# A change to a kernel

A Trainium2 kernel in raw Bass. Each change is traced through the code before it is run; then its result is given, and at the end why.

## The inputs

From the reference program:

~~~python
D_MODEL = 2048
BATCH = 1
SEQ = 256
DEPTH = 1
DEC_BATCH = 8
DEC_SEQ = 8
PAST_LEN = 2048
PAGE_SIZE = 128
N_META = 16
D_CONV = D_MODEL
CONV_W = 3
D_POOL = D_MODEL // 2
POOL_WINDOWS = (2, 4, 8, 16)
N_POOL_GROUPS = len(POOL_WINDOWS)
POOL_GROUP = D_POOL // N_POOL_GROUPS
POOL_OUT_GROUP = D_MODEL // N_POOL_GROUPS
MAX_WIN = max(POOL_WINDOWS)
D_FF = ((8 * D_MODEL // 3 + 255) // 256) * 256
D_IN = 3 * D_CONV + D_POOL + 2 * D_MODEL
SPLITS = (D_CONV, 2 * D_CONV, 3 * D_CONV, 3 * D_CONV + D_POOL, 3 * D_CONV + D_POOL + D_MODEL)
EPS = 1e-6
kernel_name = "gated_conv_pool_macaron_decoder_step"
_drawn_inputs = setup_inputs
def setup_inputs(seed: int = 0) -> dict:
    key = jax.random.key(seed)
    ks = jax.random.split(key, 24)
    f32 = jnp.float32
    def nrm(k, shape, fan_in):
        return jax.random.normal(k, shape, f32) * (fan_in ** -0.5)
    def gain(k, shape):
        return 1.0 + 0.02 * jax.random.normal(k, shape, f32)
    return {
        "x_prompt": jax.random.normal(ks[0], (BATCH, SEQ, D_MODEL), f32),
        "x_sample": jax.random.normal(ks[1], (DEC_BATCH, DEC_SEQ, D_MODEL), f32),
        "state_conv": jax.random.normal(ks[2], (DEPTH, DEC_BATCH, CONV_W - 1, D_CONV), f32),
        "state_pool": jax.random.normal(ks[3], (DEPTH, DEC_BATCH, MAX_WIN - 1, D_POOL), f32),
        "meta_tokens": jax.random.normal(ks[4], (N_META, D_MODEL), f32),
        "norm_ffn1": gain(ks[5], (DEPTH, D_MODEL)),
        "w_ffn1_gate": nrm(ks[6], (DEPTH, D_MODEL, D_FF), D_MODEL),
        "w_ffn1_up": nrm(ks[7], (DEPTH, D_MODEL, D_FF), D_MODEL),
        "w_ffn1_down": nrm(ks[8], (DEPTH, D_FF, D_MODEL), D_FF),
        "norm_mix": gain(ks[9], (DEPTH, D_MODEL)),
        "w_in": nrm(ks[10], (DEPTH, D_MODEL, D_IN), D_MODEL),
        "conv_w": nrm(ks[11], (DEPTH, CONV_W, D_CONV), CONV_W),
        "w_conv_out": nrm(ks[12], (DEPTH, D_CONV, D_MODEL), D_CONV),
        "w_pool_group": nrm(ks[13], (DEPTH, N_POOL_GROUPS, POOL_GROUP, POOL_OUT_GROUP), POOL_GROUP),
        "pool_scale": gain(ks[14], (DEPTH, D_MODEL)),
        "w_o": nrm(ks[15], (DEPTH, D_MODEL, D_MODEL), D_MODEL),
        "norm_ffn2": gain(ks[16], (DEPTH, D_MODEL)),
        "w_ffn2_gate": nrm(ks[17], (DEPTH, D_MODEL, D_FF), D_MODEL),
        "w_ffn2_up": nrm(ks[18], (DEPTH, D_MODEL, D_FF), D_MODEL),
        "w_ffn2_down": nrm(ks[19], (DEPTH, D_FF, D_MODEL), D_FF),
        "norm_final": gain(ks[20], (D_MODEL,)),
    }
def setup_inputs(seed=0):
    import zlib
    import numpy as np
    out = dict(_drawn_inputs(seed))
    spreads = {}
    factors = {'norm_ffn1': 4.47,
     'pool_scale': 33.435,
     'norm_ffn2': 8.0,
     'norm_final': 23.596,
     'state_conv': 3.967}
    for name, (base, spread) in spreads.items():
        noise = np.random.default_rng([zlib.crc32(name.encode()), seed]).standard_normal(out[name].shape)
        drawn = base * np.exp(spread * noise) if base else spread * noise
        out[name] = __import__('jax').numpy.asarray(drawn.astype(out[name].dtype))
    for name, factor in factors.items():
        out[name] = (out[name] * factor).astype(out[name].dtype)
    return out
~~~

## The kernel

This version passes the check below. Parts that the changes do not touch are left out, as marked.

~~~python
from contextlib import ExitStack
import concourse.bass as bass
from concourse import mybir
F32 = mybir.dt.float32
F32R = mybir.dt.float32r
ALU = mybir.AluOpType
ACT = mybir.ActivationFunctionType
P = 128
D = 2048
F = 5632
KD = D // P
META, SEQ = 16, 256
SEQS, STEPS = 8, 8
SAMP = SEQS * STEPS
T = META + SEQ + SAMP
# ... lines 16 to 21 left out
CONV_PAST = 2
CV = CONV_PAST + LIVE
POOL_PAST = 15
WINDOWS = (2, 4, 8, 16)
EPS = 1e-6
CHUNK = 1024
RAW = 4
SLOTS = 4
SLOT = CHUNK + 64
PROJ = 4
SPREAD = 8
SPREAD_PLAN = ((0, 0), (1, 0), (0, 1), (1, 1), (2, 0), (2, 1), (3, 0), (3, 1))
SPREAD_ENDS = (2, 3, 5, 7)
FFN_TURNS = F // 512
FFN_CHUNKS = 4 * PROJ + SPREAD
CONV_TURNS = D // 512
CONV_CHUNKS = 6 * PROJ + SPREAD
MIX_TURNS = D // 512
MIX_CHUNKS = 4 * PROJ + SPREAD
# ... lines 41 to 47 stand in the diff
N_MIX = N_CONV + CONV_TURNS * CONV_CHUNKS
N_FFN2 = N_MIX + MIX_TURNS * MIX_CHUNKS
N_ALL = N_FFN2 + FFN_TURNS * FFN_CHUNKS
# ... lines 51 to 69 left out
G_FFN1, G_MIX, G_FFN2, G_FINAL, G_SCALE, G_CONV = 0, 16, 32, 48, 64, 80
GAINS = (G_FFN1, G_MIX, G_FFN2, G_FINAL)
SEG_C = CONV_PAST + STEPS
PBUF = CONV_PAST + SEQ + SEQS * SEG_C
SEG_Z = POOL_PAST + STEPS
ZBUF = META + SEQ + SEQS * SEG_Z
CTAIL = CONV_PAST + SEQS * CONV_PAST
ZTAIL = POOL_PAST + SAMP
# ... lines 78 to 90 left out
    def __init__(self, sem, start=0):
        self.sem, self.n, self.turns, self.per, self.first = sem, start, None, 0, 0
    def up(self, k=1):
        self.n += k
    def at(self, k=0):
        return self.n + k if self.turns is None else self.turns + (self.n + k)
    def enter(self, i, per):
        self.per, self.turns, self.first = per, i * per if per else None, self.n
# ... lines 99 to 103 left out
        self.i, self.chunks = None, 0
    def enter(self, i, chunks):
        self.i, self.chunks = i, chunks
# ... lines 107 to 113 left out
def build(nc, x_prompt, x_sample, state_conv, state_pool, meta_tokens, norm_ffn1, w_ffn1_gate,
# ... lines 115 to 117 left out
    with ExitStack() as ctx:
        def sb(name, shape, dt=F32):
            return ctx.enter_context(nc.sbuf_tensor(name, shape, dt))
        def sem(name):
            return ctx.enter_context(nc.semaphore(name))
# ... lines 123 to 127 left out
        raw = sb("raw", [P, RAW, CHUNK])
# ... lines 129 to 131 left out
        ta = sb("ta", [P, 4, T])
        tb = sb("tb", [P, 4, T])
        pbuf = sb("pbuf", [P, 4, PBUF])
        ssum = sb("ssum", [P, T])
        rstd = sb("rstd", [P, T])
        tok = sb("tok", [P, 5, 3])
        warm = sb("warm", [P, 4])
        vecs_in = sb("vecs_in", [P, P])
        vecs = sb("vecs", [P, P])
# ... lines 141 to 144 left out
        ident = sb("ident", [P, P])
        ones = sb("ones", [P, P])
        bank = [ctx.enter_context(nc.psum_tensor(f"bank{b}", [P, 512], F32)) for b in range(8)]
        def x_hi(norm, k):
            at = k * ROW + XH_SHIFT[norm][k // 4]
            return xn_hi[:, at + first_of(norm):at + T]
        def x_lo(norm, k):
            at = k * ROW + XL_SHIFT[norm][k // 4]
            return xn_lo[:, at + first_of(norm):at + T]
# ... lines 154 to 159 left out
        def slot_hi(n, first=0, last=CHUNK):
            at = n % SLOTS * SLOT + w_place(n)[0]
            return w_hi[:, at + first:at + last]
        def slot_lo(n, first=0, last=CHUNK):
# ... lines 164 to 167 left out
        rows = acc_flat[:, 0:3 * D].rearrange("p (t d) -> p t d", t=3)
        squares_out = acc_flat[:, 3 * D:4 * D]
# ... lines 170 to 172 left out
        ztail_rows = acc_flat[0:ZTAIL, D:D + D // 2]
        flat_p = pbuf[:].rearrange("p a c -> p (a c)")
        zbuf = flat_p[:, 0:2 * ZBUF].rearrange("p (a c) -> p a c", a=2)
# ... lines 176 to 188 stand in the diff
        hi_done = sem("hi_done")
        lo_done = sem("lo_done")
        used = sem("used")
        ident_zero, ident_done, ones_done = sem("ident_zero"), sem("ident_done"), sem("ones_done")
        yconv_zero = sem("yconv_zero")
        turned = sem("turned")
        summed = sem("summed")
        x_copied = sem("x_copied")
        vecs_done = sem("vecs_done")
        past_done = sem("past_done")
        tok_sq = sem("tok_sq")
        diag_done = sem("diag_done")
        rstd_in = sem("rstd_in")
        sq_done = sem("sq_done")
        ssum_done = sem("ssum_done")
        root_in, root_done = sem("root_in"), sem("root_done")
        rstd_done = sem("rstd_done")
        xt_hi = sem("xt_hi")
        xn_done = sem("xn_done")
# ... lines 208 to 227 left out
        def proj_view(w, c, col):
            return w.rearrange("(k p) n -> p k n", p=P)[:, 4 * c:4 * c + 4, bass.ds(col, 256)]
        def spread_view(w, k, q):
            return w.rearrange("(k p) n -> p k n", p=P)[:, bass.ds(k, 2), 512 * q:512 * q + 512]
        block = ctx.enter_context(nc.Block())
# ... lines 233 to 275 stand in the diff
                    load(N_POOL + j, w_pool_group[0, g].rearrange("(k p) n -> p k n", p=P), 2)
                else:
                    load(N_POOL + j, proj_view(win, kind, Z0 + 256 * g), 4)
            blocks(N_CONV, CONV_TURNS, CONV_CHUNKS,
                   [(win, col) for col in (V0, C0, V0 + 256, C0 + 256, B0, B0 + 256)], w_conv_out[0])
# ... lines 281 to 283 left out
            for j in range(12):
                kg, t = j // 3, j % 3
                sp.wait_ge(rows_dve if j % 2 else rows_act, j // 2 + 1)
                dst = y_prompt[0, t * P:(t + 1) * P, :] if t < 2 else y_sample.rearrange("b s d -> (b s) d")
                sp.dma_start(dst[:, 512 * kg:512 * kg + 512],
                             rows[0:Y_ROWS[t][1], t, 512 * kg:512 * kg + 512]).then_inc(y_stored, 16)
            sp.wait_ge(y_stored, 16 * 12)
        @block.gpsimd
        def _(pool):
            pool.memset(ident[:], 0.0).then_inc(ident_zero, 1)
            pool.wait_ge(ident_zero, 1)
            pool.affine_select(out=ident[:], in_=ident[:], compare_op=ALU.not_equal, fill=1.0, base=0,
# ... lines 296 to 302 stand in the diff
            pool.dma_start(new_pool_sample[0, :, 0:POOL_PAST - STEPS, :],
                           state_pool[0, :, STEPS:POOL_PAST, :]).then_inc(tails_stored, 16)
            pool.wait_ge(tail_rows, 6)
# ... lines 306 to 314 left out
        def _(pe):
# ... lines 316 to 322 left out
            def x_of(n, half, k, first_token):
                norm = (0, 1, 1, 1, 2)[stage_of(n)]
                return half(norm, k)[:, first_token - first_of(norm):]
            def project(n, banks, first_token, norm=None, between=None):
                for c in range(PROJ):
# ... lines 328 to 335 stand in the diff
                            col = kk * 256 + t * P
                            last = three_passes(bank[b][:, 0:T - first_token], n + c, col,
                                                x_of(n, x_hi, k, first_token), x_of(n, x_lo, k, first_token),
                                                k == 0, k == KD - 1)
                    last.then_inc(used, 1)
            def spread(n, banks, width, tiles, first, last, ready):
# ... lines 342 to 344 left out
                pe.wait_ge(lo_done, ch.count(RAW + n + 1))
                for m, b in enumerate(banks):
                    for kk, k in enumerate(tiles):
                        col = kk * 512 + m * P
# ... lines 349 to 363 left out
            def loop(times, chunks, cmul, body):
# ... lines 365 to 371 left out
                for x in (hid, spr, p):
                    x.leave(times)
            def sum_squares(norm, b):
                pe.wait_ge(ssum_done, KD * norm)
                pe.matmul(bank[b][:, 0:T - first_of(norm)], ones[:], ssum[:, first_of(norm):T],
                          start=True, stop=True).then_inc(summed, 1)
# ... lines 378 to 426 stand in the diff
                pe.wait_ge(states_in, 32)
                for k in range(KD):
                    last = pe.transpose(bank[5][:, 16 * k:16 * k + 16], conv_rows[:, k * P:(k + 1) * P],
                                        ident[0:16, 0:16])
                last.then_inc(turned, 1)
                for g in range(2):
                    for k in range(4):
                        col = (4 * g + k) * P
                        last = pe.transpose(bank[6 + g][:, 120 * k:120 * k + 120], pool_rows[:, col:col + P],
                                            ident[0:120, 0:120])
                    last.then_inc(turned, 1)
            pe.wait_ge(spread_done, spr.at(-4))
            for j, (kind, a) in enumerate(POOL_PLAN):
                if kind == 0:
# ... lines 441 to 447 stand in the diff
                        pe.wait_ge(past_done, 3)
                    if a == 2:
                        pe.wait_ge(z_done, 8)
# ... lines 451 to 479 left out
            def sum_and_tails():
                sum_squares(2, 4)
                pe.wait_ge(tails_done, KD)
                for g in range(2):
                    for k in range(4):
                        last = pe.transpose(bank[2 + g][0:ZTAIL, k * P:(k + 1) * P], ztail[:, 4 * g + k, :], ident[:])
                    last.then_inc(turned, 1)
                for g in range(4):
                    if g == 3:
                        pe.wait_ge(root_in, 3)
                    for k in range(4):
# ... lines 491 to 497 stand in the diff
                    pe.wait_ge(hg_done, 4 * kg + 4)
                if j == 0:
                    pe.wait_ge(spread_done, spr.at(-4))
                if j == 4:
                    pe.wait_ge(spread_done, spr.at())
                if j == 7:
                    pe.wait_ge(ssum_done, KD * 3)
                    for t, (at, n) in enumerate(Y_ROWS):
                        last = pe.matmul(bank[7][0:n, 2 * t:2 * t + 2], ssum[:, at:at + n], ones[:, 0:2],
                                         start=True, stop=True)
                    last.then_inc(summed, 1)
                if j >= 7:
                    pe.wait_ge(rows_act if j % 2 else rows_dve, (j - 7) // 2 + 1)
                for k in range(4):
                    last = pe.transpose(bank[j % 7][0:count, k * P:(k + 1) * P],
# ... lines 513 to 515 left out
        def _(act):
            ch = Chunks()
            hid, p, gate = Tally(hid_done), Tally(p_done), Tally(gate_done)
            def split(n):
                if ch.i is None and n >= N_ALL:
                    return
                act.wait_ge(loaded[n % RAW], ch.loaded(n))
                act.wait_ge(used, ch.count(n + 1))
                act.activation(slot_hi(n), raw[:, n % RAW, :], ACT.Copy).then_inc(hi_done, 1)
            def chunk_used(n):
                act.wait_ge(used, ch.count(SLOTS + n + 1))
            def body(n0, chunks, work):
                for j in range(chunks):
# ... lines 529 to 536 stand in the diff
                    p.enter(i, cmul)
                    gate.enter(i, gates)
                    body(n0, chunks, work(i))
# ... lines 540 to 544 left out
            def hid_split(n, tiles, width, src=None):
                for t in tiles:
                    act.wait_ge(hid_done, hid.at(1))
                    hid.up()
                    x = ta[:, t, 0:width] if src is None else src[:, t % 2, 0:width]
                    act.activation(g_hi(stage_of(n), t, width), x, ACT.Copy).then_inc(hid_hi_done, 1)
# ... lines 551 to 555 left out
            def hi_of_tile(norm, gain, k):
                act.activation(x_hi(norm, k), h[:, k, first_of(norm):T], ACT.Copy,
                               scale=vecs[:, gain + k:gain + k + 1]).then_inc(xt_hi, 1)
            def square_tiles(norm, spread_before, q):
                def work(n):
                    for k in range(4 * q, 4 * q + 4):
# ... lines 562 to 565 left out
                        else:
                            act.wait_ge(sq_done, KD * 2 + k + 1)
                            act.activation(h[:, k, META:T], h[:, k, META:T], ACT.Copy,
                                           scale=vecs[:, G_FINAL + k:G_FINAL + k + 1]).then_inc(hg_done, 1)
                return work
            def root(norm, x, out):
                act.wait_ge(root_in, norm + 1)
# ... lines 573 to 596 stand in the diff
                        act.wait_ge(gate_done, gate.at(1))
                        gate.up()
                        act.activation(dst[:, t, 0:width], src[:, t, 0:width], ACT.Sigmoid).then_inc(sig_done, 1)
                return work
            def ffn(n0, first_token, next_norm, spread_before):
                width = T - first_token
                work = {
                    PROJ - 1: sigmoids(ta, tb, (0, 1), width),
                    2 * PROJ - 1: lambda n: hid_split(n, (0, 1), width),
                    3 * PROJ - 1: sigmoids(ta, tb, (2, 3), width),
                    4 * PROJ - 1: lambda n: hid_split(n, (2, 3), width),
                }
                last = dict(work)
# ... lines 610 to 623 stand in the diff
                if a:
                    act.wait_ge(hid_done, 4 * FFN_TURNS + 2 * a)
                for t in range(2):
                    last = act.activation(past_of(zbuf[:, t, META + SEQ:], SEG_Z, POOL_PAST),
                                          pool_past[:, 2 * g + t, :].rearrange("p (s c) -> p s c", s=SEQS), ACT.Copy)
                last.then_inc(z_past, 1)
            def keep_z(a, g):
                for t in range(2):
# ... lines 632 to 634 left out
                    last = act.activation(ztail[:, 2 * g + t, POOL_PAST:].rearrange("p (s c) -> p s c", s=SEQS),
                                          steps_of(zbuf[:, t, META + SEQ:], SEG_Z, POOL_PAST), ACT.Copy)
                last.then_inc(z_kept, 1)
# ... lines 638 to 653 left out
                    def work(n):
                        for t in tiles:
                            act.activation(
                                past_of(pbuf[:, t, CONV_PAST + SEQ:], SEG_C, CONV_PAST),
                                conv_past[:, bass.ds(i * 4 + t, 1), :].rearrange("p k (s c) -> p (k s) c", s=SEQS),
                                ACT.Copy).then_inc(placed, 1)
# ... lines 660 to 682 left out
                def work(n):
                    sigmoids(tb, tb, tiles, LIVE)(n)
                    hid_split(n, tiles, LIVE)
# ... lines 686 to 694 left out
            for q in range(4):
                mix_last[4 * PROJ + SPREAD_ENDS[q]] = square_tiles(2, SPREAD_MIX + KD * MIX_TURNS, q)
# ... lines 697 to 703 stand in the diff
            for g in range(6):
                tail_copy(g)
            ffn(N_FFN2, META, 3, SPREAD_FFN2 + KD)
            root(3, tok[:, 1, :], tok[:, 3, :])
            act.wait_ge(tails_stored, 16 * (4 + SEQS))
            act.wait_ge(rstd_tok, 1)
# ... lines 710 to 716 stand in the diff
        def _(dve):
            ch = Chunks()
# ... lines 719 to 721 left out
            def split(n):
                if ch.i is None and n >= N_ALL:
                    return
                dve.wait_ge(hi_done, ch.count(n + 1))
                dve.tensor_tensor(slot_lo(n), raw[:, n % RAW, :],
                                  slot_hi(n).bitcast(F32), ALU.subtract).then_inc(lo_done, 1)
            def chunk_used(n):
                dve.wait_ge(used, ch.count(SLOTS + n + 1))
            def stepped(instruction):
                instruction.then_inc(step, 1)
                stp.up()
                dve.wait_ge(step, stp.at())
# ... lines 734 to 739 left out
            def body(n0, chunks, work):
                for j in range(chunks):
# ... lines 742 to 749 stand in the diff
                        x.enter(i, k)
                    body(n0, chunks, work(i))
                ch.leave()
                for x in tallies:
                    x.leave(loops)
                if last_work is not None:
                    body(n0 + loops * chunks, chunks, last_work)
            def hid_split(n, tiles, width, src=None):
                for t in tiles:
                    dve.wait_ge(hid_hi_done, hh.at(1))
                    hh.up()
                    x = ta[:, t, 0:width] if src is None else src[:, t % 2, 0:width]
                    dve.tensor_tensor(g_lo(stage_of(n), t, width), x, g_hi(stage_of(n), t, width).bitcast(F32),
                                      ALU.subtract).then_inc(hid_lo_done, 1)
            def lo_of_tile(norm, gain, k):
                dve.wait_ge(xt_hi, KD * norm + k + 1)
                dve.scalar_tensor_tensor(out=x_lo(norm, k), in0=h[:, k, first_of(norm):T],
                                         scalar=vecs[:, gain + k:gain + k + 1],
                                         in1=x_hi(norm, k).bitcast(F32),
                                         op0=ALU.mult, op1=ALU.subtract).then_inc(xn_done, 1)
# ... lines 770 to 778 left out
            def mean(x, v):
                return dve.tensor_scalar(v, x, 1.0 / D, EPS, ALU.mult, ALU.add)
            def inverse_root(norm, v, inverse, root, out):
                dve.wait_ge(root_in, norm + 1)
                stepped(dve.reciprocal(inverse, v))
                dve.wait_ge(root_done, norm + 1)
                stepped(dve.tensor_tensor(inverse, root, inverse, ALU.mult))
                stepped(dve.scalar_tensor_tensor(out=root, in0=inverse, scalar=-0.5, in1=root,
                                                 op0=ALU.mult, op1=ALU.mult))
                return dve.scalar_tensor_tensor(out=out, in0=root, scalar=1.5, in1=inverse,
                                                op0=ALU.add, op1=ALU.mult)
            def rms_of_channels(norm, b):
                dve.wait_ge(summed, norm)
                first = first_of(norm)
                mean(bank[b][:, 0:T - first], rs[:, 0, first:T]).then_inc(root_in, 1)
                inverse_root(norm, rs[:, 0, first:T], rs[:, 1, first:T], rs[:, 2, first:T],
                             rstd[:, first:T]).then_inc(rstd_done, 1)
                dve.wait_ge(rstd_done, norm)
# ... lines 797 to 828 stand in the diff
                    def work(n):
                        chunk_used(n)
                        for t, b in zip(tiles, banks):
                            dve.tensor_tensor(ta[:, t, 0:width], bank[b][:, 0:width], rstd[:, first_token:T],
                                              ALU.mult).then_inc(gate_done, 1)
                        for t in tiles:
                            dve.wait_ge(sig_done, sig.at(1))
                            sig.up()
                            dve.tensor_tensor(ta[:, t, 0:width], ta[:, t, 0:width], tb[:, t, 0:width],
                                              ALU.mult).then_inc(step, 1)
# ... lines 839 to 845 left out
                def times_up(tiles, banks):
                    def work(n):
                        chunk_used(n)
                        dve.wait_ge(step, stp.at())
                        for t, b in zip(tiles, banks):
                            dve.tensor_tensor(ta[:, t, 0:width], ta[:, t, 0:width], bank[b][:, 0:width],
                                              ALU.mult).then_inc(hid_done, 1)
                        hid_split(n, tiles, width)
                    return work
                def add_half(q, norm=None):
                    def work(n):
                        for m in range(4 * q, 4 * q + 4):
                            spread_ready(n, m % 4)
                            out = h[:, m, first_token:T]
                            dve.scalar_tensor_tensor(out=out, in0=bank[m % 8][:, 0:width], scalar=0.5,
                                                     in1=out, op0=ALU.mult, op1=ALU.add).then_inc(spread_done, 1)
# ... lines 862 to 867 left out
                work = {
                    PROJ - 1: silu((0, 1), (0, 1)),
                    2 * PROJ - 1: times_up((0, 1), (2, 3)),
                    3 * PROJ - 1: silu((2, 3), (4, 5)),
# ... lines 872 to 881 stand in the diff
            stepped(dve.tensor_tensor(rstd_squared[:], rstd[:], rstd[:], ALU.mult))
            def pool_group(n, a, g):
                window = WINDOWS[g]
                dve.wait_ge(hid_lo_done, 4 * FFN_TURNS + 2 * a)
# ... lines 886 to 888 left out
                for t in range(2):
                    zt = bank[Z_BANKS[a][t]]
                    dve.tensor_tensor(zbuf[:, t, 0:META + SEQ], zt[:, 0:META + SEQ], rstd[:, 0:META + SEQ], ALU.mult)
                    dve.tensor_tensor(steps_of(zbuf[:, t, META + SEQ:], SEG_Z, POOL_PAST),
                                      zt[:, META + SEQ:T].rearrange("p (s c) -> p s c", s=SEQS),
                                      rstd[:, META + SEQ:T].rearrange("p (s c) -> p s c", s=SEQS),
                                      ALU.mult).then_inc(z_done, 1)
# ... lines 896 to 932 left out
                def work(n):
                    for m in range(4 * q, 4 * q + 4):
                        spread_ready(n, m % 4)
                        out = dst[:, m, first:first + LIVE]
                        dve.tensor_tensor(out, out, bank[m % 8][:, 0:LIVE], ALU.add).then_inc(spread_done, 1)
                    if norm is not None:
                        for m in range(4 * q, 4 * q + 4):
                            add_square(norm, m)
                            lo_of_tile(norm, GAINS[norm], m)
# ... lines 942 to 945 left out
                    def work(n):
                        chunk_used(n)
                        for t, b in zip(tiles, banks):
                            dve.tensor_tensor(tb[:, t, 0:CV], bank[b][:, 0:CV], rstd_squared[:, META - CONV_PAST:T],
                                              ALU.mult).then_inc(step, 1)
                            stp.up()
# ... lines 952 to 1011 left out
                    def work(n):
                        chunk_used(n)
                        scale_gates(ta, tiles, banks)
                        for t in tiles:
                            dve.wait_ge(sig_done, sig.at(1))
                            sig.up()
                            dve.tensor_tensor(ta[:, t:t + 1, 0:LIVE], ta[:, t:t + 1, 0:LIVE],
                                              yconv[:, bass.ds(i * 4 + t, 1), :], ALU.mult).then_inc(step, 1)
                            stp.up()
# ... lines 1021 to 1049 left out
            mean(bank[7][0:SAMP, 4:5], tok[0:SAMP, 1, 2:3]).then_inc(root_in, 1)
            inverse_root(3, tok[:, 1, :], tok[:, 2, :], tok[:, 3, :], tok[:, 4, :]).then_inc(rstd_tok, 1)
            dve.wait_ge(tails_stored, 16 * (4 + SEQS))
            dve.wait_ge(rstd_tok, 1)
# ... lines 1054 to 1060 stand in the diff
        'w_ffn1_up', 'w_ffn1_down', 'norm_mix', 'w_in', 'conv_w', 'w_conv_out', 'w_pool_group',
        'pool_scale', 'w_o', 'norm_ffn2', 'w_ffn2_gate', 'w_ffn2_up', 'w_ffn2_down', 'norm_final']
_OUTS = [(1, SEQ, D), (SEQS, STEPS, D), (1, 1, CONV_PAST, D), (1, 1, POOL_PAST, D // 2),
# ... lines 1064 to 1079 left out
~~~

## The check

Each version is built for the chip and then run in the instruction-level simulator with its race detector on. The run must end, and the outputs must be finite and agree with the reference within bounds. A version can fail by a data race, a semaphore race, a deadlock, NaN or inf, wrong values, a read of memory that it has not written, or a refusal by the build. The simulator fills memory that was never written with NaN and refuses most reads of bytes that still belong to an earlier tile.

## Change 1, to the kernel above

~~~diff
--- before.py
+++ after.py
@@ -41,7 +41,7 @@
 POOL_ORDER = (3, 2, 1, 0)
 POOL_CHUNKS = 4 * (PROJ + 1)
 SUM_AT = 10
-PRODUCTS_FIRST, PRODUCTS_THEN = 9, 9
+PRODUCTS_FIRST = 18
 N_FFN1 = 0
 N_POOL = N_FFN1 + FFN_TURNS * FFN_CHUNKS
 N_CONV = N_POOL + POOL_CHUNKS
@@ -176,13 +176,18 @@
         rs = flat_p[:, 0:3 * T].rearrange("p (a c) -> p a c", a=3)
         sums = [x[:].rearrange("p a c -> p (a c)")[:, 0:2 * ZBUF].rearrange("p (a c) -> p a c", a=2)
                 for x in (ta, tb)]
-        X_ROWS = ((0, P), (P, P), (2 * P, T - 2 * P))
+        T_BANKS = 6
+        x_bank = [bank[2 + k % T_BANKS] for k in range(KD)]
+        x_parts = ((0, 0, P, META), (1, 0, P, META + P), (2, 0, SAMP, META + SEQ), (2, SAMP, SAMP + META, 0))
         Y_ROWS = ((META, P), (META + P, P), (META + SEQ, SAMP))
         def steps_of(row, seg, past):
             return row.rearrange("p (s c) -> p s c", c=seg)[:, :, past:seg]
         def past_of(row, seg, past):
             return row.rearrange("p (s c) -> p s c", c=seg)[:, :, 0:past]
-        x_in = [sem(f"x_in{t}") for t in range(3)]
+        x_in = [sem(f"x_in{b}") for b in range(4)]
+        gain_in, gain_turned, gain_done = sem("gain_in"), sem("gain_turned"), sem("gain_done")
+        x_turned, x_copied_act = sem("x_turned"), sem("x_copied_act")
+        vecs_turned, rstd_kept = sem("vecs_turned"), sem("rstd_kept")
         vecs_in_done, states_in = sem("vecs_in_done"), sem("states_in")
         tok_set = sem("tok_set")
         loaded = [sem(f"loaded{s}") for s in range(RAW)]
@@ -233,43 +238,61 @@
         @block.sync
         def _(sp):
             ch = Chunks()
-            sp.dma_start(rows[0:META, 0, :], meta_tokens).then_inc(x_in[0], 16)
-            sp.dma_start(rows[META:P, 0, :], x_prompt[0, 0:P - META, :]).then_inc(x_in[0], 16)
-            sp.dma_start(rows[:, 1, :], x_prompt[0, P - META:2 * P - META, :]).then_inc(x_in[1], 16)
+            gate1 = w_ffn1_gate[0]
+            prompt_rows = x_prompt[0].rearrange("(t p) d -> p t d", p=P)
+            sample_rows = x_sample.rearrange("b s d -> (b s) d")
             flat = "l d -> (l d)"
+            def first_weights(c):
+                sp.dma_start(raw[:, c, :].rearrange("p (k n) -> p k n", k=4),
+                             gate1.rearrange("(k p) n -> p k n", p=P)[:, 4 * c:4 * c + 4, 0:256]
+                             ).then_inc(loaded[c], 16)
+            def x_columns(b):
+                cols = slice(512 * b, 512 * b + 512)
+                if b:
+                    sp.dma_start(rows[:, 0:2, cols], prompt_rows[:, :, cols]).then_inc(x_in[b], 16)
+                sp.dma_start(rows[0:SAMP, 2, cols], sample_rows[:, cols]).then_inc(x_in[b], 16)
+            first_weights(0)
+            sp.dma_start(vecs_in[0:16, :], norm_ffn1.rearrange(flat).rearrange("(k p) -> k p", p=P)
+                         ).then_inc(gain_in, 16)
+            x_columns(0)
+            for b in range(1, 4):
+                first_weights(b)
+                x_columns(b)
             for v, (src, n) in enumerate((
-                    (norm_ffn1.rearrange(flat), 16), (norm_mix.rearrange(flat), 16),
-                    (norm_ffn2.rearrange(flat), 16), (norm_final, 16),
+                    (norm_mix.rearrange(flat), 16), (norm_ffn2.rearrange(flat), 16), (norm_final, 16),
                     (pool_scale.rearrange(flat), 16), (conv_w.rearrange("l w d -> (l w d)"), 48))):
-                sp.dma_start(vecs_in[16 * v:16 * v + n, :],
+                sp.dma_start(vecs_in[16 * v + 16:16 * v + 16 + n, :],
                              src.rearrange("(k p) -> k p", p=P)).then_inc(vecs_in_done, 16)
-            sp.dma_start(rows[0:META, 2, :], x_prompt[0, 2 * P - META:SEQ, :]).then_inc(x_in[2], 16)
-            sp.dma_start(rows[META:META + SAMP, 2, :],
-                         x_sample.rearrange("b s d -> (b s) d")).then_inc(x_in[2], 16)
             def load(n, src, k_tiles, at_start=False):
                 sp.wait_ge(lo_done, ch.count(n + 1))
                 if at_start:
                     sp.sem_inc(slot_seen_free, 1)
                 sp.dma_start(raw[:, n % RAW, :].rearrange("p (k n) -> p k n", k=k_tiles),
                              src).then_inc(loaded[n % RAW], 16)
-            def blocks(n0, times, chunks, projections, spread_over):
+            def turn(n0, col, k, projections, spread_over, skip=0):
+                n = n0
+                for w, first in projections:
+                    for c in range(PROJ):
+                        if n >= n0 + skip:
+                            load(n, proj_view(w, c, col + first), 4, first + c == 0)
+                        n += 1
+                for q, half in SPREAD_PLAN:
+                    load(n, spread_view(spread_over, k + 2 * half, q), 2)
+                    n += 1
+            def blocks(n0, times, chunks, projections, spread_over, done=0):
                 assert chunks % RAW == 0
-                with sp.Fori(0, times) as i:
+                with sp.Fori(0, times - done) as i:
                     ch.enter(i, chunks)
-                    col, k = sp.snap(i * 512), sp.snap(i * 4)
-                    n = n0
-                    for w, first in projections:
-                        for c in range(PROJ):
-                            load(n, proj_view(w, c, col + first), 4, first + c == 0)
-                            n += 1
-                    for q, half in SPREAD_PLAN:
-                        load(n, spread_view(spread_over, k + 2 * half, q), 2)
-                        n += 1
+                    col, k = sp.snap(i * 512 + 512 * done), sp.snap(i * 4 + 4 * done)
+                    turn(n0 + done * chunks, col, k, projections, spread_over)
                 ch.leave()
-            def ffn(n0, gate, up, down):
-                blocks(n0, FFN_TURNS, FFN_CHUNKS, ((gate, 0), (up, 0), (gate, 256), (up, 256)), down)
+            def ffn(n0, gate, up, down, done=0):
+                projections = ((gate, 0), (up, 0), (gate, 256), (up, 256))
+                if done:
+                    turn(n0, 0, 0, projections, down, skip=RAW)
+                blocks(n0, FFN_TURNS, FFN_CHUNKS, projections, down, done)
             win = w_in[0]
-            ffn(N_FFN1, w_ffn1_gate[0], w_ffn1_up[0], w_ffn1_down[0])
+            ffn(N_FFN1, w_ffn1_gate[0], w_ffn1_up[0], w_ffn1_down[0], done=1)
             for j, (kind, a) in enumerate(POOL_PLAN):
                 g = POOL_ORDER[a]
                 if kind == "map":
@@ -296,7 +319,8 @@
                                pattern=[[-1, P]], channel_multiplier=1).then_inc(ident_done, 1)
             pool.memset(ones[:], 1.0).then_inc(ones_done, 1)
             pool.wait_ge(tok_sq, 3)
-            pool.wait_ge(x_copied, 12)
+            pool.wait_ge(x_copied, 8)
+            pool.wait_ge(x_copied_act, 8)
             pool.dma_start(conv_rows, state_conv.rearrange("l b w d -> (l b w) d")).then_inc(states_in, 16)
             pool.dma_start(pool_rows, state_pool.rearrange("l b w d -> (l b w) d")).then_inc(states_in, 16)
             pool.memset(yconv, 0.0).then_inc(yconv_zero, 1)
@@ -328,8 +352,8 @@
                     pe.wait_ge(lo_done, ch.count(RAW + n + c + 1))
                     for kk in range(4):
                         k = 4 * c + kk
-                        if between is not None and k == between[0]:
-                            between[1]()
+                        if between is not None and k in between:
+                            between[k]()
                         if norm is not None:
                             pe.wait_ge(xn_done, KD * norm + k + 1)
                         for t, b in enumerate(banks):
@@ -378,49 +402,56 @@
             def keep_busy(products):
                 for _ in range(products):
                     pe.matmul(bank[7][:, 0:P], ident[:], ident[:], start=True, stop=True)
+            def turn_x(b):
+                pe.wait_ge(x_in[b], 48 if b == 0 else 32)
+                for k in range(4 * b, 4 * b + 4):
+                    if k >= T_BANKS:
+                        old = k - T_BANKS
+                        pe.wait_ge(xn_done, old + 1)
+                        if old % 4 < 2:
+                            pe.wait_ge(x_copied, old // 4 * 2 + old % 4 + 1)
+                        else:
+                            pe.wait_ge(x_copied_act, old // 4 * 2 + old % 4 - 1)
+                    for t, a, z, at in x_parts:
+                        last = pe.transpose(x_bank[k][:, at:at + z - a], rows[a:z, t, k * P:k * P + P], ident[a:z, a:z])
+                    last.then_inc(x_turned, 1)
+            def spread_rstd():
+                pe.wait_ge(vecs_in_done, 16 * 5)
+                pe.transpose(bank[7][:, 0:P], vecs_in[:], ident[:]).then_inc(vecs_turned, 1)
+                pe.wait_ge(ones_done, 1)
+                pe.wait_ge(diag_done, 3)
+                for t, a, z, at in x_parts:
+                    n = P if t < 2 else SAMP + META
+                    last = pe.matmul(bank[6][:, at:at + z - a], ones[0:n, :], tb[0:n, t, a:z], start=True, stop=True)
+                last.then_inc(rstd_in, 1)
+            pe.sem_inc(used, SLOTS)
             pe.wait_ge(ident_done, 1)
             keep_busy(PRODUCTS_FIRST)
-            for t, (first, count) in enumerate(X_ROWS):
-                if t == 2:
-                    pe.wait_ge(vecs_in_done, 16 * 6)
-                    pe.wait_ge(x_copied, 5)
-                    pe.transpose(bank[4][:, 0:P], vecs_in[:], ident[:]).then_inc(turned, 1)
-                pe.wait_ge(x_in[t], 16 if t == 1 else 32)
-                for kg in range(4):
-                    if t == 2:
-                        pe.wait_ge(x_copied, kg + 1)
-                    for k in range(4):
-                        last = pe.transpose(bank[(4 * t + kg) % 8][:, k * count:(k + 1) * count],
-                                            rows[0:count, t, (4 * kg + k) * P:(4 * kg + k + 1) * P],
-                                            ident[0:count, 0:count])
-                    last.then_inc(turned, 1)
-            def spread_rstd():
-                pe.wait_ge(ones_done, 1)
-                pe.wait_ge(diag_done, 3)
-                for t, (first, count) in enumerate(X_ROWS):
-                    last = pe.matmul(bank[5][:, first:first + count], ones[0:count, :], tb[0:count, t, 0:count],
-                                     start=True, stop=True)
-                last.then_inc(rstd_in, 1)
-            pe.wait_ge(x_copied, 8)
-            keep_busy(PRODUCTS_THEN)
-            pe.sem_inc(used, SLOTS)
-            pe.wait_ge(x_copied, 12)
-            def ffn_block(n, first_token, norm=None, between=None):
+            pe.wait_ge(gain_in, 16)
+            pe.transpose(bank[0][:, 0:16], vecs_in[0:16, :], ident[0:16, 0:16]).then_inc(gain_turned, 1)
+            turn_x(0)
+            def ffn_block(n, first_token, norm=None, between=None, between_up=None):
                 pe.wait_ge(spread_done, spr.at(-4))
                 project(n, (0, 1), first_token, norm, between)
+                if norm == 0:
+                    pe.wait_ge(x_copied, 8)
+                    pe.wait_ge(x_copied_act, 8)
                 if norm == 2:
                     pe.wait_ge(tail_rows, 2)
-                project(n + PROJ, (2, 3), first_token)
+                project(n + PROJ, (2, 3), first_token, None, between_up)
                 pe.wait_ge(spread_done, spr.at())
                 if norm == 2:
                     pe.wait_ge(tail_rows, 6)
                 project(n + 2 * PROJ, (4, 5), first_token)
+                if norm == 0:
+                    pe.wait_ge(vecs_done, 1)
+                    pe.wait_ge(rstd_kept, 1)
                 project(n + 3 * PROJ, (6, 7), first_token)
                 spread_all(n + 4 * PROJ, T - first_token)
-            def ffn(n0, first_token, norm, between):
-                ffn_block(n0, first_token, norm, between)
+            def ffn(n0, first_token, norm, between, between_up=None):
+                ffn_block(n0, first_token, norm, between, between_up)
                 loop(FFN_TURNS - 1, FFN_CHUNKS, 0, lambda: ffn_block(n0 + FFN_CHUNKS, first_token))
-            ffn(N_FFN1, 0, 0, (SUM_AT - 2, spread_rstd))
+            ffn(N_FFN1, 0, 0, {4 * b - 2: lambda b=b: turn_x(b) for b in (1, 2, 3)}, {12: spread_rstd})
             def sum_and_states():
                 pe.wait_ge(spread_done, spr.at())
                 sum_squares(1, 4)
@@ -441,7 +472,7 @@
                     if a >= 2:
                         pe.wait_ge(z_done, 2 * (a - 1))
                     project(N_POOL + j, Z_BANKS[a], 0, 1 if a == 0 else None,
-                            (SUM_AT, sum_and_states) if a == 0 else None)
+                            {SUM_AT: sum_and_states} if a == 0 else None)
                 elif kind == "map":
                     if a == 0:
                         pe.wait_ge(root_in, 2)
@@ -491,7 +522,7 @@
                         last = pe.transpose(bank[TAIL_BANKS[2 + g]][0:CTAIL, k * P:(k + 1) * P],
                                             ctail[:, 4 * g + k, :], ident[:])
                     last.then_inc(turned, 1)
-            ffn(N_FFN2, META, 2, (SUM_AT, sum_and_tails))
+            ffn(N_FFN2, META, 2, {SUM_AT: sum_and_tails})
             for j in range(12):
                 kg, (first, count) = j // 3, Y_ROWS[j % 3]
                 if j % 3 == 0:
@@ -529,8 +560,11 @@
                     if j in work:
                         work[j](n0 + j)
                     split(n0 + j + SLOTS)
-            def stage(n0, times, chunks, cmul, work, last_work=None, gates=0):
+            def stage(n0, times, chunks, cmul, work, last_work=None, gates=0, first_work=None):
                 loops = times if last_work is None else times - 1
+                if first_work is not None:
+                    body(n0, chunks, first_work)
+                    n0, loops = n0 + chunks, loops - 1
                 with act.Fori(0, loops) as i:
                     ch.enter(i, chunks)
                     hid.enter(i, 4)
@@ -573,24 +607,32 @@
                 act.activation(out, x, ACT.Sqrt).then_inc(root_done, 1)
             def load_root(norm):
                 act.activation(warm[:, norm:norm + 1], ones[:, 0:1], ACT.Sqrt)
+            act.dma_start(rows[:, 0:2, 0:512], x_prompt[0].rearrange("(t p) d -> p t d", p=P)[:, :, 0:512]
+                          ).then_inc(x_in[0], 16)
+            act.dma_start(rows[SAMP:SAMP + META, 2, :], meta_tokens).then_inc(x_in[0], 16)
             act.wait_ge(ones_done, 1)
             load_root(0)
-            act.wait_ge(tok_set, 1)
-            for t, (first, count) in enumerate(X_ROWS):
-                act.wait_ge(x_in[t], 16 if t == 1 else 32)
-                if t:
-                    act.wait_ge(tok_sq, t)
-                act.activation(squares_out[0:count, :], rows[0:count, t, :], ACT.Square,
-                               accum_out=tok[0:count, 0, t:t + 1]).then_inc(tok_sq, 1)
-            for n in range(SLOTS):
-                split(n)
-                if n == 0:
-                    act.wait_ge(vecs_done, 1)
-                act.wait_ge(x_copied, 8 + n + 1)
-                if n == 1:
-                    root(0, tok[:, 1, :], tok[:, 3, :])
-                for k in range(4 * n, 4 * n + 4):
-                    hi_of_tile(0, G_FFN1, k)
+            for b in range(4):
+                split(b)
+                if b == 0:
+                    act.wait_ge(gain_done, 1)
+                for k in range(4 * b, 4 * b + 4):
+                    act.wait_ge(x_turned, k + 1)
+                    act.activation(x_hi(0, k), x_bank[k][:, 0:T], ACT.Copy,
+                                   scale=vecs[:, G_FFN1 + k:G_FFN1 + k + 1]).then_inc(xt_hi, 1)
+                for k in (4 * b + 2, 4 * b + 3):
+                    act.wait_ge(xn_done, k + 1)
+                    act.activation(h[:, k, :], x_bank[k][:, 0:T], ACT.Copy).then_inc(x_copied_act, 1)
+            def square_rows(t):
+                def work(n):
+                    count = P if t < 2 else SAMP + META
+                    if t == 0:
+                        act.wait_ge(tok_set, 1)
+                    else:
+                        act.wait_ge(tok_sq, t)
+                    act.activation(squares_out[0:count, :], rows[0:count, t, :], ACT.Square,
+                                   accum_out=tok[0:count, 0, t:t + 1]).then_inc(tok_sq, 1)
+                return work
             def sigmoids(src, dst, tiles, width):
                 def work(n):
                     for t in tiles:
@@ -610,14 +652,26 @@
                 for q in range(4):
                     last[4 * PROJ + SPREAD_ENDS[q]] = square_tiles(next_norm, spread_before + KD * (FFN_TURNS - 1), q)
                 last[4 * PROJ] = lambda n: load_root(next_norm)
-                stage(n0, FFN_TURNS, FFN_CHUNKS, 0, lambda i: work, last, gates=4)
+                first = None
+                if next_norm == 1:
+                    first = {
+                        1: square_rows(0),
+                        2: square_rows(1),
+                        3: square_rows(2),
+                        PROJ: lambda n: root(0, tok[:, 1, :], tok[:, 3, :]),
+                        2 * PROJ - 1: sigmoids(ta, tb, (0, 1), width),
+                        2 * PROJ: lambda n: hid_split(n, (0, 1), width),
+                        3 * PROJ - 1: sigmoids(ta, tb, (2, 3), width),
+                        4 * PROJ - 1: lambda n: hid_split(n, (2, 3), width),
+                    }
+                stage(n0, FFN_TURNS, FFN_CHUNKS, 0, lambda i: work, last, gates=4, first_work=first)
             ffn(N_FFN1, 0, 1, KD)
             root(1, rs[:, 0, :], rs[:, 2, :])
             for g, (dst, src) in enumerate((
                     (conv_past[:].rearrange("p k c -> p (k c)"), bank[5][:, 0:256]),
                     (pool_past[:, 0:4, :].rearrange("p k c -> p (k c)"), bank[6][:, 0:480]),
                     (pool_past[:, 4:8, :].rearrange("p k c -> p (k c)"), bank[7][:, 0:480]))):
-                act.wait_ge(turned, 14 + g)
+                act.wait_ge(turned, 1 + g)
                 act.activation(dst, src, ACT.Copy).then_inc(past_done, 1)
             def place_past(a, g):
                 act.wait_ge(rstd_done, 1)
@@ -697,7 +751,7 @@
             stage(N_MIX, MIX_TURNS, MIX_CHUNKS, 0, lambda i: mix_work, mix_last, gates=8)
             root(2, rs[:, 0, META:T], rs[:, 2, META:T])
             def tail_copy(g):
-                act.wait_ge(turned, 16 + g + 1)
+                act.wait_ge(turned, 3 + g + 1)
                 n_rows, dst = (ZTAIL, ztail_rows[:, 512 * g:512 * g + 512]) if g < 2 else (
                     CTAIL, ctail_rows[:, 512 * (g - 2):512 * (g - 2) + 512])
                 act.activation(dst, bank[TAIL_BANKS[g]][0:n_rows, :], ACT.Copy).then_inc(tail_rows, 1)
@@ -710,7 +764,7 @@
             for j in range(0, 12, 2):
                 kg, t = j // 3, j % 3
                 n_rows = Y_ROWS[t][1]
-                act.wait_ge(turned, 22 + j + 1)
+                act.wait_ge(turned, 9 + j + 1)
                 act.activation(rows[0:n_rows, t, 512 * kg:512 * kg + 512], bank[j % 7][0:n_rows, :],
                                ACT.Copy, scale=tok[0:n_rows, 4, t:t + 1]).then_inc(rows_act, 1)
         @block.vector
@@ -742,8 +796,11 @@
                     if j in work:
                         work[j](n0 + j)
                     split(n0 + j + SLOTS)
-            def stage(n0, times, chunks, per, work, last_work=None):
+            def stage(n0, times, chunks, per, work, last_work=None, first_work=None):
                 loops = times if last_work is None else times - 1
+                if first_work is not None:
+                    body(n0, chunks, first_work)
+                    n0, loops = n0 + chunks, loops - 1
                 with dve.Fori(0, loops) as i:
                     ch.enter(i, chunks)
                     for x, k in zip(tallies, per):
@@ -797,32 +854,37 @@
             dve.sem_inc(lo_done, RAW)
             dve.sem_inc(spread_done, KD)
             dve.memset(tok[:], 1.0).then_inc(tok_set, 1)
-            for j in range(12):
-                t, kg = j // 4, j % 4
-                first, count = X_ROWS[t]
-                if j == 8:
-                    dve.wait_ge(turned, 9)
-                    dve.tensor_copy(vecs[:], bank[4][:, 0:P]).then_inc(vecs_done, 1)
-                dve.wait_ge(turned, j + 1 + (j >= 8))
-                dve.tensor_copy(h[:, 4 * kg:4 * kg + 4, first:first + count],
-                                bank[j % 8][:, 0:4 * count].rearrange("p (k c) -> p k c", k=4)).then_inc(x_copied, 1)
-            dve.wait_ge(vecs_done, 1)
-            for n in range(SLOTS):
-                split(n)
-                for k in range(4 * n, 4 * n + 4):
-                    lo_of_tile(0, G_FFN1, k)
-                if n == 0:
-                    dve.wait_ge(tok_set, 1)
-                    dve.wait_ge(tok_sq, 3)
-                    mean(tok[:, 0, :], tok[:, 1, :]).then_inc(root_in, 1)
-                if n == 1:
-                    stepped(inverse_root(0, tok[:, 1, :], tok[:, 2, :], tok[:, 3, :], tok[:, 4, :]))
-                    dve.wait_ge(ident_done, 1)
-                    for t, (first, count) in enumerate(X_ROWS):
-                        dve.tensor_scalar(tb[0:count, t, 0:count], ident[0:count, 0:count],
-                                          tok[0:count, 4, t:t + 1], None, ALU.mult).then_inc(diag_done, 1)
-            dve.wait_ge(rstd_in, 1)
-            stepped(dve.tensor_copy(rstd[:], bank[5][:, 0:T]))
+            dve.wait_ge(gain_turned, 1)
+            dve.tensor_copy(vecs[:, 0:16], bank[0][:, 0:16]).then_inc(gain_done, 1)
+            dve.wait_ge(gain_done, 1)
+            for b in range(4):
+                split(b)
+                for k in range(4 * b, 4 * b + 4):
+                    dve.wait_ge(xt_hi, k + 1)
+                    dve.scalar_tensor_tensor(out=x_lo(0, k), in0=x_bank[k][:, 0:T],
+                                             scalar=vecs[:, G_FFN1 + k:G_FFN1 + k + 1],
+                                             in1=x_hi(0, k).bitcast(F32),
+                                             op0=ALU.mult, op1=ALU.subtract).then_inc(xn_done, 1)
+                for k in (4 * b, 4 * b + 1):
+                    dve.tensor_copy(h[:, k, :], x_bank[k][:, 0:T]).then_inc(x_copied, 1)
+            def mean_of_rows(n):
+                dve.wait_ge(tok_set, 1)
+                dve.wait_ge(tok_sq, 3)
+                mean(tok[:, 0, :], tok[:, 1, :]).then_inc(root_in, 1)
+            def diagonals(n):
+                stepped(inverse_root(0, tok[:, 1, :], tok[:, 2, :], tok[:, 3, :], tok[:, 4, :]))
+                dve.wait_ge(ident_done, 1)
+                for t in range(3):
+                    count = P if t < 2 else SAMP + META
+                    dve.tensor_scalar(tb[0:count, t, 0:count], ident[0:count, 0:count],
+                                      tok[0:count, 4, t:t + 1], None, ALU.mult).then_inc(diag_done, 1)
+            def keep_rstd(n):
+                dve.wait_ge(vecs_turned, 1)
+                dve.tensor_copy(vecs[:, 16:P], bank[7][:, 16:P]).then_inc(vecs_done, 1)
+                dve.wait_ge(rstd_in, 1)
+                dve.tensor_copy(rstd[:], bank[6][:, 0:T]).then_inc(rstd_kept, 1)
+                dve.wait_ge(rstd_kept, 1)
+                dve.wait_ge(vecs_done, 1)
             def ffn(n0, first_token, next_norm):
                 width = T - first_token
                 def silu(tiles, banks):
@@ -872,10 +934,26 @@
                     4 * PROJ - 1: times_up((2, 3), (6, 7)),
                 }
                 last = dict(work)
+                first = None
+                if next_norm == 1:
+                    silu_first = silu((0, 1), (0, 1))
+                    def rstd_and_silu(n):
+                        keep_rstd(n)
+                        silu_first(n)
+                    first = {
+                        PROJ: mean_of_rows,
+                        PROJ + 1: diagonals,
+                        2 * PROJ - 1: rstd_and_silu,
+                        2 * PROJ: times_up((0, 1), (2, 3)),
+                        3 * PROJ - 1: silu((2, 3), (4, 5)),
+                        4 * PROJ - 1: times_up((2, 3), (6, 7)),
+                    }
+                    for q in range(4):
+                        first[4 * PROJ + SPREAD_ENDS[q]] = add_half(q)
                 for q in range(4):
                     work[4 * PROJ + SPREAD_ENDS[q]] = add_half(q)
                     last[4 * PROJ + SPREAD_ENDS[q]] = add_half(q, next_norm)
-                stage(n0, FFN_TURNS, FFN_CHUNKS, (4, 4, 8, 0, 0, 12), lambda i: work, last)
+                stage(n0, FFN_TURNS, FFN_CHUNKS, (4, 4, 8, 0, 0, 12), lambda i: work, last, first)
             ffn(N_FFN1, 0, 1)
             rms_of_channels(1, 4)
             rstd_squared = ssum
@@ -1054,7 +1132,7 @@
             for j in range(1, 12, 2):
                 kg, t = j // 3, j % 3
                 n_rows = Y_ROWS[t][1]
-                dve.wait_ge(turned, 22 + j + 1)
+                dve.wait_ge(turned, 9 + j + 1)
                 dve.tensor_scalar(rows[0:n_rows, t, 512 * kg:512 * kg + 512], bank[j % 7][0:n_rows, :],
                                   tok[0:n_rows, 4, t:t + 1], None, ALU.mult).then_inc(rows_dve, 1)
 _INS = ['x_prompt', 'x_sample', 'state_conv', 'state_pool', 'meta_tokens', 'norm_ffn1', 'w_ffn1_gate',
~~~

### Trace

1. Hunks, in order.
 - Constants: one `PRODUCTS_FIRST = 18`.
 - Setup: `x_bank` (banks 2..7), `x_parts`, four `x_in`, seven new semaphores besides.
 - SP: first four weight chunks, row columns and gain rows issued directly; `turn`, `skip`, `done`.
 - Pool: `x_copied` 8 plus `x_copied_act` 8.
 - PE: `between` becomes a dict; `turn_x`, `spread_rstd` on banks 6 and 7, new waits in `ffn_block`.
 - ACT: two DMAs, hi tiles straight from PSUM, half the copies to `h`, squares moved into the first turn; `first_work`.
 - DVE: lo tiles from PSUM, the other half of `h`, `mean_of_rows`, `diagonals`, `keep_rstd`, `first_work`.
 - `turned` counts lowered by 13.

2. Row loads. `x_in[0]` gets 16 from SP's sample columns and 32 from ACT's two DMAs; PE waits 48. For b = 1..3, two DMAs and a wait of 32. The meta DMA writes all columns of `rows[64:80, 2, :]` and counts in `x_in[0]`, which PE passes before any later b. Destinations are disjoint. Only full totals are waited on, as the Trainium skill requires of DMA counts from shared semaphores.

3. Token places. `x_parts` gives columns 16..143, 144..271, 272..335 and 0..15: 336 = T, no gap or overlap. Samples sit on partitions 0..63, meta on 64..79. The transpose of `rows[64:80, ...]` takes `ident[64:80, 64:80]`, a 16×16 identity on the same partitions; start 64 is a legal row position.

4. Does that transpose collide with the sample part? The sample part uses rows 0..63 and the meta part rows from 64, both writing `x_bank[k]`, with no wait between. The skill's PSUM page says different row tiles may not write one bank at the same time, and that error 1004 was measured within one tiling mode. Here the heights are 64 and 16, perhaps different modes. Both are on one queue and the columns are disjoint, so no bytes are shared. Whether the check models this hazard does not follow from the printed lines; it remains a risk.

5. Weight start. `first_weights(c)` brings each `loaded[c]` to 16 and fills `raw` slots 0..3. `turn(..., skip=RAW)` begins at n = 4, waiting `lo_done` 5: the seed of 4 plus lo of chunk 0. Then `Fori(0, 10)` runs from n0 + 24 with col 512 and k 4. Chunk numbers agree with the consumers. One `slot_seen_free` increment disappears with skipped chunk 0; no printed line waits on that semaphore, and any waiter is in lines left out.

6. Gains. `gain_in` 16, transpose to bank 0, DVE copies `vecs[:, 0:16]`, and both ACT and DVE wait `gain_done`. PE's first product into bank 0 waits `xn_done` 1, which DVE gives after that copy.

7. `turn_x` by hand. b = 0: k 0..3 in banks 2..5, no reuse wait. At k = 2 of the first projection, b = 1: k 4, 5 in banks 6, 7; k 6 in bank 2 waits `xn_done` 1, `x_copied` 1; k 7 waits 2, 2. Those need only `x_turned` 4 and chunk 0's split. b = 2, called at k = 6: k 8, 9 wait `x_copied_act` 1, 2; k 10, 11 wait `x_copied` 3, 4. These need `x_turned` 8, already issued, and chunk 1's split, which `used` = 4 admits. b = 3, at k = 10: `x_copied_act` 3, 4, then `x_copied` 5, 6, from group 2 at most, needing `x_turned` 12. No wait points ahead.

8. Can ACT and DVE read one bank together? ACT reads tile k for hi; DVE's lo waits `xt_hi` k + 1. DVE then copies k = 4b, 4b + 1, whose ACT reads are over. ACT copies 4b + 2, 4b + 3 only after `xn_done` k + 1. Every bank has one reader at a time. PE refills after both `xn_done` and the copy that reads last.

9. End of the first projection. PE waits `x_copied` 8 and `x_copied_act` 8, eight each over four groups. Banks 2, 3 (tiles 12, 13), 6 (10) and 7 (11) are then free for the up projection and `spread_rstd`.

10. Statistics. ACT's j = 1, 2, 3 square the three row groups. ACT passed `x_turned` 16, behind PE's `x_in` waits, so all rows are present; `tok_set` and the `tok_sq` chain order the writes. DVE j = 4 waits `tok_sq` 3 after split 7, which ACT issues at its j = 3. `root_in` 1 then releases ACT's `root` at j = 4; `root_done` 1 releases DVE's j = 5 `diagonals`.

11. Does PE's `diag_done` 3 at up-k 12 close a cycle? That is in chunk 7. DVE must pass split 8, needing ACT's split 8 and `used` 9, which is chunk 4 consumed; PE is past it. No cycle. DVE j = 7 then gets `vecs_turned` and `rstd_in`, and `chunk_used(7)` needs `used` 12, reached after chunk 7. PE can finish chunk 8, as lo 8 came at DVE j = 4, so j = 8 `times_up` finds `used` 13. Lo 9..11 come by j = 7, and chunk 12's waits on `vecs_done`, `rstd_kept` are met at j = 7.

12. `spread_rstd` values. `ones[0:80]` against `tb[0:80, 2, a:z]` sums each diagonal column for 0..63 and 64..79. DVE writes exactly `tb[0:80, 2, 0:80]`, so nothing unwritten is read. Sigmoids overwrite `tb` only after `gate_done`, itself behind DVE's `rstd_in` wait.

13. `vecs[:, 16:]` on ACT: no printed ACT wait on `vecs_done` is left. DVE waits it in `keep_rstd` before any `gate_done`, and ACT waits `gate_done` in the first turn, before gains at 16 and up are read.

14. `h`. DVE's first `add_half` touches tiles ACT wrote. Its spread waits follow PE products issued after PE's `x_copied_act` 8 wait. Ordered.

15. `rows` reuse. Pool's DMAs wait `tok_sq` 3 and all sixteen copies, which imply all transposes ended.

16. Tallies. The first body raises them once and loops fall to 9; `n0` advances 24, and the last body starts at 24 + 216 = 240 = 10 × 24. ACT's hid and gate take 4 each in the first body, as per turn. DVE passes `last, first` in parameter order. The `leave` bodies and ACT's tail lines are left out.

17. `turned`. The 12 row increments and one for `vecs` are gone. States use 1..3, tails 4..9, outputs from 10: 14 → 1, 17 → 4, 23 → 10. Consistent.

18. Weighing: no certain fault appears. The riskiest new access is the refill of an `x_bank` while two engines read it, closed by `pe.wait_ge(xn_done, old + 1)` with the matching copy wait. What remains open is the row-tile pair of step 4 and the unseen uses of `slot_seen_free`. The forecast is a pass.

Verdict before the run: it passes the check (chance of passing: 79 in 100).

### Result

The version passed the check. It also gave the right result on a Trainium2 chip.

## Why change 1 passed

A near version failed with a data race:

~~~text
PsumBankConflict: PSUM bank conflict (core 0): Activation READ(bank4) and the earlier DVE READ(bank4) both use PSUM bank 4, partitions 0-31, and nothing orders them: the earlier instruction is DVE instruction #6 and engine Activation is only synchronized with DVE instructions through #2.
[cut]
~~~

From that version to this one:

~~~diff
--- before.py
+++ after.py
@@ -622,4 +622,5 @@
                                    scale=vecs[:, G_FFN1 + k:G_FFN1 + k + 1]).then_inc(xt_hi, 1)
                 for k in (4 * b + 2, 4 * b + 3):
+                    act.wait_ge(xn_done, k + 1)
                     act.activation(h[:, k, :], x_bank[k][:, 0:T], ACT.Copy).then_inc(x_copied_act, 1)
             def square_rows(t):
~~~

The closest break was two engines reading one PSUM bank. For tiles 4b + 2 and 4b + 3, DVE's `scalar_tensor_tensor` reads `x_bank[k]` for the lo part, and ACT reads the same bank again to fill `h[:, k, :]`. DVE's lo waits on `xt_hi`, so it follows ACT's first read. Only `act.wait_ge(xn_done, k + 1)` makes ACT's second read follow DVE's lo.

The near version lacks exactly that line. ACT then knows of DVE only what an earlier wait told it, likely `gain_done`, which fits "through #2". The message names bank 4; `2 + k % T_BANKS` gives bank 4 at k = 2, the first tile ACT copies. DVE #6 is likely the lo of tile 2.

The rule that decides, from the message and the skill's PSUM page alike: two engines on one bank and quadrant need an order, even when both only read. The page reports read-with-read collisions as a hardware error on trn2, mostly with wrong data. The near version on the chip: not run.

The other half needs no added wait: DVE copies tiles 4b and 4b + 1 after ACT's hi reads, through `xt_hi`. PE's refill is held by its waits on `xn_done` and on the copy that read last.

The trace in hindsight. Step 8 decided it: it pairs ACT's copies with `xn_done` k + 1, the very line the near version lacks. Step 18 ranked the PE refill as riskiest, while the near version shows the read against read beside it was the closest break. Recounted and right: the `turn_x` waits in step 7, the banks in step 9, 24 + 216 = 240 in step 16, and the 13 removed `turned` increments in step 17. Step 5 (`slot_seen_free`) and step 16 (`leave`, tallies) rested partly on left-out lines; the pass settles both for the simulator. Step 4's row-tile doubt stayed open as a guess: the simulator raised nothing and the chip run gave the right result, which is no general guarantee.

To carry over. When work on a PSUM tile is shared out between ACT and DVE, list every read of each bank by each engine and find the wait that orders each pair, since two reads of one bank and quadrant also conflict.
